# A change to a kernel

A Trainium2 kernel in raw Bass. Each change is traced through the code before it is run; then its result is given, and at the end why.

## The inputs

From the reference program:

~~~python
D_MODEL = 1024
BATCH = 1
SEQ = 512
DEPTH = 1
DEC_BATCH = 8
DEC_SEQ = 4
PAST_LEN = 4096
PAGE_SIZE = 128
N_BRANCH = 4
BRANCH_W = D_MODEL // N_BRANCH
GDN_H = 4
GDN_DK = 64
GDN_DV = BRANCH_W // GDN_H
HG_H = 4
HG_DK = 64
HG_DV = BRANCH_W // HG_H
SSD_H = 8
SSD_P = BRANCH_W // SSD_H
SSD_N = 64
SSD_G = 2
ML_H = 4
ML_DK = 64
ML_DV = BRANCH_W // ML_H
CONV_K = 4
CHUNK = 64
D_FF = -(-8 * D_MODEL // (3 * 256)) * 256
EPS = 1e-6
NEG = -1e30
GDN_CONV_W = 2 * GDN_H * GDN_DK + GDN_H * GDN_DV
SSD_CONV_W = SSD_H * SSD_P + 2 * SSD_G * SSD_N
IN_SPLITS = (GDN_CONV_W, GDN_H * GDN_DV, GDN_H, GDN_H,
             HG_H * HG_DK, HG_H * HG_DK, HG_H * HG_DV, HG_H * HG_DV,
             SSD_H * SSD_P, SSD_CONV_W, SSD_H,
             ML_H * ML_DK, ML_H * ML_DK, ML_H * ML_DV, ML_H * ML_DV, ML_H, ML_H,
             N_BRANCH * D_MODEL)
kernel_name = 'hybrid_gdn_hgrn2_ssd_mlstm_step'
~~~

## The kernel

This version passes the check below. Parts that the changes do not touch are left out, as marked.

~~~python
from contextlib import ExitStack
import numpy as np
import concourse.bass as bass
from concourse import mybir
F32 = mybir.dt.float32
F32R = mybir.dt.float32r
U32 = mybir.dt.uint32
ALU = mybir.AluOpType
ACT = mybir.ActivationFunctionType
AX = mybir.AxisListType
P = 128
D = 1024
KD = D // P
T = 512
B0, C0, SCR = 5120, 8704, 11264
NB, ND = 8, 4
NS = NB * ND
TA = T + NS
HN = TA // 2
NT = T // P
# ... lines 21 to 25 left out
R = 4
SLOT = 2048
MIX_ORDER = [0, 1, 2, 9, 10, 4, 5, 6, 11, 12, 13]
EARLY = 2 * len(MIX_ORDER)
MIX_ORDER += [8, 14]
Z_ORDER = [3, 7]
GROUP_COLS = [0, 256, 512, 768, 1032, 1288, 1544, 1800, 2056, 2312, 2568, 2832, 3088, 3344, 3600]
C_GB, C_GA, C_DT, C_MI, C_MF, C_GATE = 1024, 1028, 2824, 3856, 3860, 3864
GQ, GK, GV, GZ, HQ, HF, HI, HG, SZ, SX, SB, SC, MQ, MK, MV, MO = 0, 2, 4, 6, 8, 10, 12, 14, 16, 18, 20, 21, 22, 24, 26, 28
BR = [GV, GV + 1, HI, HI + 1, SX, SX + 1, MV, MV + 1]
CONV_G, CONV_S = [0, 1, 2, 3, 4, 5], [18, 19, 20, 21]
R_G, R_S, R_M, NR, R_I, R_B = 4, 32, 64, 96, 96, 100
# ... lines 38 to 43 stand in the diff
LAG = 8
PIECE = KF // 2 * P
M_GATE = len(Z_TILES)
# ... lines 47 to 51 left out
V_ADAB, V_N1, V_N2, V_NF, V_GCW, V_GCB, V_SCW, V_SCB, V_1 = 0, 48, 56, 64, 72, 96, 102, 118, 122
V_SN, V_GN, V_HN, V_MN, V_2 = 122, 124, 125, 126, 127
# ... lines 54 to 74 left out
class Chain:
    def __init__(self, sem, stages):
        self.sem, self.stages = sem, stages
        self.at = {(t, name): n for n, (t, name, _) in enumerate(stages)}
    def begin(self, eng, t, name):
        n = self.at[(t, name)]
        if n:
            eng.wait_ge(self.sem, n)
    def after(self, eng, t, name):
        eng.wait_ge(self.sem, self.at[(t, name)] + 1)
# ... lines 85 to 168 left out
READ_OF = {g: (u, part) for (u, part), g in RESULT.items()}
# ... lines 170 to 201 left out
def cost(name, engine, t=0):
# ... lines 203 to 208 left out
def shared_order(chains):
    free = {"pe": 0.0, "dve": 0.0, "act": 0.0}
    at = {c: 0 for c in chains}
    when = {}
    ready = {c: 0.0 for c in chains}
    out, unit, part_, evac = [], 0, 0, []
# ... lines 215 to 219 left out
    while unit < UNITS or any(at[c] < len(chains[c]) for c in chains):
# ... lines 221 to 278 left out
        elif c == "x":
# ... lines 280 to 286 left out
            if part_ == PARTS[kind]:
                unit, part_ = unit + 1, 0
# ... lines 289 to 298 left out
def trunk(nc, A, O):
    ctx = ExitStack()
    with ctx:
        ctx.enter_context(nc.allow_non_contiguous_dma(reason="state vectors, a few KB"))
        def sb(name, shape):
            return ctx.enter_context(nc.sbuf_tensor(name, shape, F32))
        def sem(name):
            return ctx.enter_context(nc.semaphore(name))
        ps = ctx.enter_context(nc.psum_tensor("ps", [P, 8, 512], F32))
        cst = sb("cst", [P, K_N])
        vt = sb("vt", [P, V_2])
        mod = sb("mod", [P, 6 * KD, NB + 1])
        coef = sb("coef", [P, KD, NB + 1])
        rstd = sb("rstd", [P, TA])
# ... lines 313 to 337 left out
        guards = [nc.sbuf_tensor(name, shape, F32) for name, shape in twice]
        ring, hT, pj, scr, _ = (g.__enter__() for g in guards)
        for g in reversed(guards):
            g.__exit__(None, None, None)
        ring_parts, hT_parts, pj_parts, scr_parts, h_hi = (ctx.enter_context(nc.sbuf_tensor(name + "_parts", shape, F32R)) for name, shape in twice)
# ... lines 343 to 345 left out
        ada_rows = part(4744, 2048)
        cT = part(C0 - 256, KD * 32).rearrange("p (k b) -> p k b", b=32)
        xT0 = part(0, KD * TA).rearrange("p (k n) -> p k n", n=TA)
# ... lines 349 to 352 left out
        vrow = part(4488, 2 * P).rearrange("p (a c) -> p a c", a=2)
# ... lines 354 to 373 left out
        h_lo = hT_parts[:, :, :]
        w_hi, w_lo = ([scr_parts[:, B0 + (2 * e + q) * PIECE:B0 + (2 * e + q + 1) * PIECE] for e in range(2)] for q in range(2))
        def mix_weights(i, e):
            n, c = load_of[("mixer", i // 2)], i % 2
            return (b[:, n % R, :].rearrange("p (k c) -> p k c", k=KD)[:, 4 * e:4 * e + 4, c * P:(c + 1) * P] for b in (ring, ring_parts))
        last_tile = 2 * len(MIX_ORDER) - 1
        def mix_hi(i, e):
            b = wx_hi[:, e, :] if i % 2 == 0 or i == last_tile else pj_parts[:, MO + e, 0:512]
            return b.rearrange("p (k c) -> p k c", c=P)
# ... lines 383 to 409 left out
        sum_groups = cst[:, K_SUM:K_SUM + NB + 1]
        b64 = cst[:, K_B64:K_B64 + P]
        ones = cst[:, K_ONE:K_ONE + P]
# ... lines 413 to 416 left out
        d_cst, d_vec, d_x, d_c, d_wsm, d_row, d_hist, d_st = (sem(n) for n in
            ("d_cst", "d_vec", "d_x", "d_c", "d_wsm", "d_row", "d_hist", "d_st"))
        d_q = {n: sem(f"d_q_{n}") for n in ("gdn", "hgrn", "ssd", "mlstm")}
        d_wb = [sem("d_wb0"), sem("d_wb1")]
        d_xout, d_xin = sem("d_xout"), sem("d_xin")
        d_tail_g, d_tail_s = sem("d_tail_g"), sem("d_tail_s")
        w_split_hi, w_split = sem("w_split_hi"), sem("w_split")
        w_done = sem("w_done")
        gate_read = sem("gate_read")
        act_hi, act_split = sem("act_hi"), sem("act_split")
        normed = sem("normed")
        high_done = sem("high_done")
        z_ready, rows_out = sem("z_ready"), sem("rows_out")
        q_out = {n: sem(f"q_out_{n}") for n in ("ssd", "gdn", "hgrn", "mlstm")}
        x_split_hi, x_split, x_half = sem("x_split_hi"), sem("x_split"), sem("x_half")
        h_split_hi, h_split = sem("h_split_hi"), sem("h_split")
        rms_ready, branch_ready = sem("rms_ready"), sem("branch_ready")
        merged = sem("merged")
        squared, summed = sem("squared"), sem("summed")
# ... lines 436 to 451 stand in the diff
        hgrn = Chain(hgrn_s, [s for t in (PRE, *PAIRS) for s in hgrn_stages(t)])
        rest = Chain(rest_s, [s for t in (PRE, *tiles) for s in ssd_stages(t)] + [s for t in tiles for s in mlstm_stages(t)])
        order = shared_order({"g": gdn.stages, "h": hgrn.stages, "s": rest.stages})
        mid = [("mod2", "dve")]
        for n in range(4):
            mid += [(f"o_sq{n}", "dve"), (f"o_ss{n}", "pe"), (f"o_rs{n}", "act")]
# ... lines 458 to 470 stand in the diff
                window.append(("mixer", v // 2))
            if kind == "mix":
                last_unit[("mixer", v // 2)] = RESULT[(u, 3)]
            if kind == "ada":
                for e in range(2):
                    load_of[("ada2", 2 * v + e)] = len(window)
                    window.append(("ada2", 2 * v + e))
                    last_unit[("ada2", 2 * v + e)] = RESULT[(u, 1)]
        tiles_before = {"wout": 0, "ffa": 8, "ffb": 30}
        def landed(eng, slot, n):
            if isinstance(n, int):
                eng.wait_ge(w_in_slot[slot], 32 * (n // R + 1))
            else:
                eng.wait_ge(w_in_slot[slot], n * (32 // R) + (32 - slot * (32 // R)))
        block = ctx.enter_context(nc.Block())
        @block.sync
        def _(sp):
# ... lines 488 to 490 left out
            sp.dma_start(xtok(pj), A["x_prompt"][0].rearrange("(a p) d -> p a d", p=P)).then_inc(d_x, 16)
            sp.dma_start(xstok(pj), A["x_sample"].rearrange("b t d -> (b t) d")).then_inc(d_x, 16)
            def kp(name):
                return A[name][0].rearrange("(k p) c -> p k c", p=P)
            def load(kind, slot, idx):
                full = ring[:, slot, :]
                if kind in ("ada1", "ada2", "mixer", "z", "wout"):
                    src = kp({"ada1": "ada_w", "ada2": "ada_w", "mixer": "w_in", "z": "w_in", "wout": "w_out"}[kind])
# ... lines 499 to 505 stand in the diff
                elif kind == "gate":
                    dst = full.rearrange("p (k e c) -> p k e c", k=KD, e=2)
                    for e in range(2):
                        c0 = C_GATE + (2 * (idx % 2) + e) * D + idx // 2 * P
                        sp.dma_start(dst[:, :, e, :], kp("w_in")[:, :, c0:c0 + P]).then_inc(w_in_slot[slot], 16)
                elif kind == "ffa":
                    dst = full.rearrange("p (k e c) -> p k e c", k=KD, e=2)
                    for e in range(2):
                        sp.dma_start(dst[:, :, e, :], kp("ffn_w_in")[:, :, bass.ds(idx * P + e * FF, P)]).then_inc(w_in_slot[slot], 16)
                else:
                    dst = full[:, 0:11 * P].rearrange("p (k c) -> p k c", c=P)
                    e, d = idx
                    for k0, k1 in ((0, 6), (6, 11)):
                        sp.dma_start(dst[:, k0:k1, :], kp("ffn_w_out")[:, 11 * e + k0:11 * e + k1, bass.ds(d * P, P)]).then_inc(w_in_slot[slot], 16)
            def vectors():
                rows = lambda a, n: A[a].rearrange("o (r c) -> (o r) c", c=P)
                for name, at, n in (("ada_b", V_ADAB, 48), ("norm1_w", V_N1, 8), ("norm2_w", V_N2, 8),
                                    ("gdn_conv_b", V_GCB, 6), ("ssd_conv_b", V_SCB, 4)):
                    sp.dma_start(vrow[at:at + n, 0, :], rows(name, n)).then_inc(d_vec, 16)
                sp.dma_start(vrow[V_NF:V_NF + 8, 0, :], A["final_norm_w"].rearrange("(r c) -> r c", c=P)).then_inc(d_vec, 16)
                sp.dma_start(vrow[V_GCW:V_GCW + 24, 0, :], A["gdn_conv_w"].rearrange("o k (r c) -> (o k r) c", c=P)).then_inc(d_vec, 16)
                sp.dma_start(vrow[V_SCW:V_SCW + 16, 0, :], A["ssd_conv_w"].rearrange("o k (r c) -> (o k r) c", c=P)).then_inc(d_vec, 16)
                sp.dma_start(vrow[0:2, 1, :], rows("ssd_norm_w", 2)).then_inc(d_vec, 16)
                for n, name in enumerate(("gdn_norm_w", "hg_norm_w", "ml_norm_w")):
                    for h in range(2):
                        sp.dma_start(vrow[2 + n:3 + n, 1, h * DK:(h + 1) * DK], A[name]).then_inc(d_vec, 16)
                sp.dma_start(hrow[0:1, 256:264], A["ssd_d"]).then_inc(d_vec, 16)
# ... lines 533 to 544 stand in the diff
            for at, name, c in ((R_G, "gdn_dt_bias", 0), (R_S, "ssd_dt_bias", 0), (R_M, "ml_b_f", 0),
                                (R_G, "gdn_a_log", 1), (R_S, "ssd_a_log", 1), (R_M, "ml_b_i", 2)):
# ... lines 547 to 554 stand in the diff
                    sp.wait_ge(w_used, hidx + 1)
# ... lines 556 to 569 stand in the diff
                            for Qx, name, d in ((Q_g, "state_gdn", "gdn"), (Q_h, "state_hgrn", "hgrn")):
                                sp.dma_start(Qx[at, p], A[name][0, :, h].rearrange("b k v -> k b v")).then_inc(d_q[d], 16)
                            sp.dma_start(Q_n[at, p, :], A["state_mlstm_n"][0, :, h].rearrange("b k -> k b")).then_inc(d_q["mlstm"], 16)
# ... lines 573 to 575 left out
            rest.after(sp, NT, "s_statec")
# ... lines 577 to 580 left out
            def store(dst, src):
                sp.dma_start(dst, src).then_inc(stored, 16)
                stored_at[0] += 16
            def heads(dst, S):
                for p in range(2):
                    for q in range(2):
                        store(dst[2 * p + q], S[q * DK:(q + 1) * DK, p])
            def qheads(dst, S, name):
                for p in range(2):
                    for q in range(2):
                        sp.dma_start(dst[:, 2 * p + q].rearrange("b k v -> k b v"), S[q * DK:(q + 1) * DK, p]).then_inc(q_out[name], 16)
# ... lines 592 to 631 left out
            for idx in range(R):
                sp.wait_ge(w_split, M_GATE + 2 * (counts["gate"] - R + idx) + 2)
# ... lines 634 to 664 left out
        def _(pool):
# ... lines 666 to 674 left out
            for chain, name, tl, po, so, d in ((gdn, "g_tailc", g_tail, O[3], O[11], d_tail_g), (rest, "s_tailc", s_tail, O[6], O[14], d_tail_s)):
                chain.after(pool, PRE, name)
                pool.dma_start(po[0, 0], tl[NS - 3:NS, :]).then_inc(d, 16)
                for b in range(NB):
                    r0 = NS + ND * b + 1
                    pool.dma_start(so[0, b], tl[r0:r0 + 3, :]).then_inc(d, 16)
        @block.tensor
        def _(pe):
            def mm(out, lhsT, rhs, start=True, stop=True):
                return pe.matmul(out, lhsT, rhs, start=start, stop=stop, skip_group_check=True)
            def tr(out, in_):
                n = in_.shape[0]
                return pe.transpose(out, in_, ident[0:n, 0:n])
            pe.wait_ge(d_cst, 16)
            pre.begin(pe, 0, "ct")
# ... lines 690 to 725 stand in the diff
                    last = mm(ps[:, 4 + h, 0:HN], ones, pair_buf[d % 2][:, h * HN:(h + 1) * HN], d == 0, d == KD - 1)
                last.then_inc(summed, 1)
            def three(out, wh, wl, hi, lo, start, stop):
                mm(out, wh, hi, start, False)
                mm(out, wl, hi, False, False)
                return mm(out, wh, lo, False, stop)
            def unit_part(u, part_):
                kind, v = SEQUENCE[u]
                bank = part_ % 2 if kind == "mix" else 0 if kind == "ada" else 1
                if (part_ < 2 if kind == "mix" else part_ == 0) and BANK_FREE[(u, bank)]:
                    pe.wait_ge(x_read, BANK_FREE[(u, bank)])
                if kind == "mix":
                    e, h = part_ // 2, part_ % 2
                    if h == 0:
                        pe.wait_ge(x_split, 2 * v + e + 1)
# ... lines 741 to 747 stand in the diff
                        last.then_inc(x_half, 1)
# ... lines 749 to 755 stand in the diff
                        last = mm(ps[:, bank, c * 9:(c + 1) * 9], rstd[:, c * P:(c + 1) * P], sum_groups)
                if (u, part_) in RESULT:
                    last.then_inc(x_done, 1)
            def pick(h, n):
                return ident[0:NR, h:h + 1].to_broadcast([NR, n])
# ... lines 761 to 768 left out
            def tails(feats, hist, bank):
                for n in range(len(feats)):
                    tr(ps[:, bank + 1, 256 + n * 24:256 + (n + 1) * 24], hist[0:3 * NB, n * P:(n + 1) * P])
                for n, f in enumerate(feats):
                    last = tr(ps[0:2 * NS, bank + n // 4, (n % 4) * P:(n % 4 + 1) * P], pj[:, f, T - NS:TA])
# ... lines 774 to 1080 left out
            def hgrn_pe():
# ... lines 1082 to 1087 left out
                for t in PAIRS:
# ... lines 1089 to 1129 left out
                                col = j * P + p * DK
                                last = mm(ps[half(q), 6 + b, col:col + DK], S[half(q), p, :], f(hQ)[half(q), p, block(0, j, b)], False, j == 1 and p == 1)
                    last.then_inc(hgrn_s, 1)
# ... lines 1133 to 1139 stand in the diff
                        last = three(ps[:, 2 + h, 0:HN], wsm_hi[:, k, :], wsm_lo[:, k, :], h_hi[:, k, c], h_lo[:, k, c], k == 0, k == KD - 1)
                last.then_inc(rest_s, 1)
                yield
                for n in range(3):
                    rest.begin(pe, PRE, f"s_rcol{n}")
                    for t in range(2 * n, min(2 * n + 2, NT + 1)):
                        c0, w = t * P, (P if t < NT else NS)
                        for m, src in enumerate((RS(scr), RK(scr), Vr, RN(scr))):
                            last = tr(ps[0:w, 2 + t % 2, m * NR:(m + 1) * NR], src[0:NR, c0:c0 + w])
# ... lines 1149 to 1229 left out
                for t in range(NT + 1):
# ... lines 1231 to 1264 left out
                    else:
# ... lines 1266 to 1270 left out
                        outputs(t, 2, on, v(bD), S_n, Q_n[:, :, :].unsqueeze(3).to_broadcast([P, 2, NB, DK]), f(bQ), 256).then_inc(rest_s, 1)
# ... lines 1272 to 1336 left out
            for j in range(KD):
                if j >= 2:
                    pe.wait_ge(tile_read, tiles_before["wout"] + j - 1)
# ... lines 1340 to 1346 left out
            def ffa(idx, par):
                later = not isinstance(idx, int) or idx >= 2
                if later:
                    pe.wait_ge(tile_read, idx + (tiles_before["ffa"] - 1))
# ... lines 1351 to 1369 left out
            def ffb(d, par, kind):
                if kind == "later":
                    pe.wait_ge(tile_read, d + (tiles_before["ffb"] - 1))
# ... lines 1373 to 1376 left out
            for d in range(2):
                pe.wait_ge(tile_read, tiles_before["ffb"] + (d - 1))
# ... lines 1379 to 1384 left out
            def turn(t, bank, k0=0):
                w = P if t < NT else NS
                for k in range(k0, KD):
                    if t == 0:
                        pe.wait_ge(y_ready, k + 1)
                    last = tr(ps[0:w, bank + k // 4, (k % 4) * P:(k % 4 + 1) * P], xT[:, k, t * P:t * P + w])
# ... lines 1391 to 1394 left out
            pe.wait_ge(tile_read, tiles_before["ffb"] + KD)
# ... lines 1396 to 1398 left out
            for t in range(NT + 1):
                w = P if t < NT else NS
                last = mm(ps[0:w, 4, t:t + 1], rstd[0:1, t * P:t * P + w], ones[0:1, 0:1])
# ... lines 1402 to 1407 left out
        def _(act):
            pre.begin(act, 0, "silc")
# ... lines 1410 to 1426 stand in the diff
                act.activation(dst, src, ACT.Ln, scale=scale, bias=colp[:, 3:4])
                act.drain()
# ... lines 1429 to 1435 stand in the diff
                landed(act, n % R, n)
                user = i - 1 if i == last_tile else i - 2
                if user >= 0 and e == 0:
                    act.wait_ge(x_half, user + 1)
                elif user >= 0:
                    act.wait_ge(x_done, TILE_DONE[user])
# ... lines 1442 to 1453 stand in the diff
                u, part_ = READ_OF[g]
                kind, v = SEQUENCE[u]
                if kind == "mix":
                    f, h = 2 * MIX_ORDER[v // 2] + v % 2, part_ % 2
                    if f == SZ:
                        act.wait_ge(q_out["ssd"], 128)
                    act.activation(pj[:, f, h * HN:(h + 1) * HN], ps[:, h, 0:HN], ACT.Copy).then_inc(x_read, 1)
                elif kind == "ada":
                    act.activation(rstd[:, 0:512], ps[:, 0, :], ACT.Copy).then_inc(x_read, 1)
                else:
                    c0 = 16 + 4 * v
                    act.activation(mod[:, c0:c0 + 4, :].rearrange("p c b -> p (c b)"), ps[:, 1, 0:36], ACT.Copy).then_inc(x_read, 1)
            def gdn_act():
# ... lines 1467 to 1477 left out
                for t in PAIRS:
# ... lines 1479 to 1483 left out
                    act.activation(gT[0:w, 0:n4], ps[0:w, 4, 0:n4], ACT.Copy).then_inc(gdn_s, 1)
                    yield
                    for n in levels_of(t)[1:]:
                        gdn.begin(act, t, f"g_xc{n}")
                        act.activation(gX[0:w, 0:n4], ps[0:w, 4, 0:n4], ACT.Copy).then_inc(gdn_s, 1)
# ... lines 1489 to 1495 left out
                    else:
                        act.activation(g_sk[:, 0:2 * w], ps[:, 4, 0:2 * w], ACT.Copy).then_inc(gdn_s, 1)
                    yield
            def hgrn_act():
# ... lines 1500 to 1515 left out
                for f in range(2):
                    for name, x, src in ((f"h_ls{f}", a_, pj[:, HF + f, :]), (f"h_ln{f}", b_, b_)):
# ... lines 1518 to 1522 left out
                        act.activation(x, x, ACT.Ln, bias=1.0).then_inc(hgrn_s, 1)
# ... lines 1524 to 1535 left out
            def rest_act():
                rest.begin(act, PRE, "s_whi")
                act.wait_ge(d_wsm, 80)
                act.activation(wsm_hi, wsm, ACT.Copy).then_inc(rest_s, 1)
# ... lines 1540 to 1576 left out
            def high(m, at=None, n_at=None):
# ... lines 1578 to 1582 left out
                act.activation(hi, src, ACT.Copy).then_inc(w_split_hi, 1)
# ... lines 1584 to 1587 left out
            def z_out(m):
                act.wait_ge(w_done, m + 1)
                act.wait_ge(q_out[("gdn", "hgrn")[m // 2]], 64)
                act.activation(two(pj[:, Z_TILES[m], :]), ps[:, 2 * (m % 2):2 * (m % 2) + 2, 0:HN], ACT.Copy).then_inc(gate_read, 1)
            def gate_out(k):
# ... lines 1593 to 1595 left out
                act.activation(two(gates[k % len(gates)]), ps[:, 2 * (k % 2):2 * (k % 2) + 2, 0:HN], ACT.Sigmoid).then_inc(gate_read, 1)
            def merged_high(d):
                act.wait_ge(merged, d + 1)
                act.activation(m_hi[d], merged_t(pj, d), ACT.Copy).then_inc(act_hi, 1)
# ... lines 1600 to 1625 left out
            for k in range(3, 4 * KD):
                if k == GBUF.index(SB):
# ... lines 1628 to 1636 left out
            act.wait_ge(lin_done, 4 * KD - 3)
            merged_high(6)
            merged_high(7)
# ... lines 1640 to 1649 stand in the diff
                m = M_FFA + 2 * ((r + 1) % R) if not last else M_FFB
                for q in range(2):
                    at = i * 2 + (M_FFA + 2 + q)
                    high(m + q, at=at, n_at=i + (first["ffa"] + 1) if not last else None)
                    if q == 0:
                        act.wait_ge(w_done, i * 2 + (M_FFA + 1))
                        act.wait_ge(lin_read, i + (4 * KD - 1))
                        act.activation(two(pair_buf[e][:, :]), ps[:, 2 * e:2 * e + 2, 0:HN], ACT.Silu).then_inc(tile_read, 1)
# ... lines 1658 to 1661 left out
            for k in range(8):
                act.activation(f_hi[k], pj[:, 8 + k, :], ACT.Copy).then_inc(act_hi, 1)
            ff_act(KF - 1, 1, last=True)
            mid.after(act, 0, "ffac")
            for k in range(8, KF):
                act.activation(f_hi[k], pj[:, 8 + k, :], ACT.Copy).then_inc(act_hi, 1)
# ... lines 1668 to 1674 left out
            for t in range(NT + 1):
                w = P if t < NT else NS
                act.wait_ge(y_done, t + 1)
                act.activation(ytok(pj, t)[:, 0:512], ps[0:w, Y_BANK[t], :], ACT.Identity, scale=coef[0:w, 0, t:t + 1]).then_inc(y_act, 1)
        @block.vector
        def _(dve):
            MUL, ADD, SUB = ALU.mult, ALU.add, ALU.subtract
            def tt(out, a, b, op):
                r = dve.tensor_tensor(out, a, b, op)
                dve.drain()
                return r
            def ts(out, a, s1, s2, op0, op1=None):
                r = dve.tensor_scalar(out, a, s1, s2, op0, *([op1] if op1 is not None else []))
                dve.drain()
                return r
# ... lines 1690 to 1693 left out
            def cp(out, a):
                r = dve.tensor_copy(out, a)
                dve.drain()
                return r
            def done(chain):
                dve.drain().then_inc(chain.sem, 1)
# ... lines 1700 to 1704 left out
            dve.drain().then_inc(zeroed, 1)
            pre.begin(dve, 0, "ctc")
            dve.wait_ge(c_clear, 1)
# ... lines 1708 to 1734 stand in the diff
            def weights_low(i, e):
# ... lines 1736 to 1753 stand in the diff
                    wd = P * min(4, n - b)
                    dve.tensor_copy(tl[0:2 * NS, b * P:b * P + wd], ps[0:2 * NS, bank + b // 4, 0:wd])
                sp7 = spad.rearrange("p (f b k) -> p f b k", f=n, k=7)
                dve.tensor_copy(sp7[:, :, :, 0:3], ps[:, bank + 1, 256:256 + 24 * n].rearrange("p (f b k) -> p f b k", f=n, k=3))
                for m, f in enumerate(feats):
                    dve.tensor_copy(sp7[:, m, :, 3:7], pj[:, f, T:TA].rearrange("p (b t) -> p b t", t=ND))
            def conv(f, acc, hist7, w_, b_):
                sa = acc[:, T:TA].rearrange("p (b t) -> p b t", t=ND)
                dve.tensor_scalar(acc[:, 0:T], pj[:, f, 0:T], w_[3], b_, MUL, ADD)
                ts(sa, hist7[:, :, 3:7], w_[3], b_, MUL, ADD)
# ... lines 1764 to 1767 left out
            two = lambda b: b.rearrange("p (h n) -> p h n", h=2)
# ... lines 1769 to 1791 left out
            def rest_pre():
# ... lines 1793 to 1795 left out
                dve.tensor_tensor(wsm_lo, wsm, wsm_hi.bitcast(F32), SUB).then_inc(rest_s, 1)
# ... lines 1797 to 1924 left out
            def decays(t, w, D, bank, row, chain):
# ... lines 1926 to 1931 left out
                dve.tensor_tensor(D4, D4, neg(t).unsqueeze(1).to_broadcast([w, 4, l]), ADD).then_inc(chain.sem, 1)
# ... lines 1933 to 2013 left out
            def gdn_dve():
                yield from gdn_pre()
                for t in PAIRS:
# ... lines 2017 to 2045 left out
                    dve.tensor_tensor(D_, D_, neg(t).unsqueeze(1).to_broadcast([P, 8, DK]), ADD).then_inc(gdn_s, 1)
# ... lines 2047 to 2325 left out
            def low(m, at=None):
                _, src = piece(m)
                hi, lo = parts(m)
                dve.wait_ge(w_split_hi, (m if at is None else at) + 1)
                dve.tensor_tensor(lo, src, hi.bitcast(F32), SUB).then_inc(w_split, 1)
# ... lines 2331 to 2362 left out
            def merged_low(d):
                dve.wait_ge(act_hi, d + 1)
                dve.tensor_tensor(m_lo[d], merged_t(pj, d), m_hi[d].bitcast(F32), SUB).then_inc(act_split, 1)
            for k in range(4 * KD):
# ... lines 2367 to 2373 left out
                if k % 4 == 0:
                    dve.tensor_tensor(two(out), gate_t, lift, MUL).then_inc(lin_read, 1)
                    dve.drain()
                else:
                    dve.tensor_tensor(two(Rr[:, :]), gate_t, lift, MUL).then_inc(lin_read, 1)
# ... lines 2379 to 2412 left out
            dve.drain().then_inc(normed, 1)
            normalise(xT, 0)
            dve.wait_ge(high_done, 1)
            dve.tensor_tensor(h_lo[:, :, T:TA], hT[:, :, T:TA], h_hi[:, :, T:TA].bitcast(F32), SUB).then_inc(act_split, 1)
            for k in range(KD):
# ... lines 2418 to 2420 left out
                dve.scalar_tensor_tensor(out=h_lo[:, k, 0:T], in0=hT[:, k, 0:T], scalar=mod[:, 24 + k, 0:1],
                                         in1=h_hi[:, k, 0:T].bitcast(F32), op0=ADD, op1=SUB).then_inc(act_split, 1)
            def ff_dve(i, r, last=False):
# ... lines 2424 to 2427 left out
                dve.wait_ge(tile_read, i + (tiles_before["ffa"] + 1))
                dve.wait_ge(w_done, i * 2 + (M_FFA + 2))
                out = pj[:, 8 + i, :] if isinstance(i, int) else pj[:, bass.ds(i + 8, 1), :].rearrange("p o n -> p (o n)")
                dve.tensor_tensor(two(out), two(pair_buf[e][:, :]), ps[:, 4 + 2 * e:6 + 2 * e, 0:HN], MUL).then_inc(lin_read, 1)
# ... lines 2432 to 2434 left out
            def ff_low(k):
                dve.wait_ge(act_hi, KD + k + 1)
                dve.tensor_tensor(f_lo[k], pj[:, 8 + k, :], f_hi[k].bitcast(F32), SUB).then_inc(act_split, 1)
# ... lines 2438 to 2445 left out
            for d in range(KD):
# ... lines 2447 to 2452 left out
                dve.tensor_scalar(xT[:, d, :], xT[:, d, :], vt[:, V_NF + d:V_NF + d + 1], None, MUL).then_inc(y_ready, 1)
            mid.begin(dve, 0, "colc3")
            for t in range(NT + 1):
                w = P if t < NT else NS
                dve.tensor_copy(coef[0:w, 0, t:t + 1], ps[0:w, 4, t:t + 1])
            done(mid)
            for t in range(NT + 1):
# ... lines 2460 to 2465 stand in the diff
    return pj[:, :, :].rearrange("p a b -> p (a b)")[0:NS, NT * D:NT * D + D]
def ctok(pj):
    return pj[:, :, :].rearrange("p a b -> p (a b)")[:, NT * D + D:NT * D + 2 * D]
def ytok(pj, t):
    return pj[:, :, :].rearrange("p a b -> p (a b)")[0:(P if t < NT else NS), t * D:(t + 1) * D]
# ... lines 2471 to 2482 left out
_INS = ['x_prompt', 'x_sample', 'c_prompt', 'c_sample', 'state_gdn', 'state_gdn_conv', 'state_hgrn', 'state_ssd',
        'state_ssd_conv', 'state_mlstm_c', 'state_mlstm_n', 'state_mlstm_m', 'ada_w', 'ada_b', 'norm1_w', 'norm2_w', 'w_in',
# ... lines 2485 to 2504 left out
~~~

## The check

Each version is built for the chip and then run in the instruction-level simulator with its race detector on. The run must end, and the outputs must be finite and agree with the reference within bounds. A version can fail by a data race, a semaphore race, a deadlock, NaN or inf, wrong values, a read of memory that it has not written, or a refusal by the build. The simulator fills memory that was never written with NaN and refuses most reads of bytes that still belong to an earlier tile.

## Change 1, to the kernel above

~~~diff
--- before.py
+++ after.py
@@ -38,6 +38,7 @@
 T_G, T_S, T_M, NCOL = 0, 4, 12, 16
 LEVELS = [1, 2, 4, 8, 16, 32]
 Y_BANK = [6, 0, 2, 6, 0]
+ADA_ORDER = [0, 1, 4, 5, 2, 3, 6, 7]
 MERGED, MERGED_HI = [0, 1, 2, 3, 6, 7, 8, 9], [14, 15, 16, 17, 28, 29, 4, 5]
 GBUF = [10, 11, 24, 25, 20, 21]
 Z_TILES = [2 * g + c for g in Z_ORDER for c in range(2)]
@@ -436,16 +437,15 @@
         y_ready, y_done, y_act, y_dve = (sem(n) for n in ("y_ready", "y_done", "y_act", "y_dve"))
         w_in_slot = [sem(f"w_in_slot{n}") for n in range(R)]
         w_used = sem("w_used")
+        d_ada = [sem(f"d_ada{n}") for n in range(4)]
+        x_turned, x_copied, x_squared, x_summed, turned = (sem(n) for n in ("x_turned", "x_copied", "x_squared", "x_summed", "turned"))
         zeroed, c_clear = sem("zeroed"), sem("c_clear")
         x_done, x_read = sem("x_done"), sem("x_read")
         tile_read = sem("tile_read")
         lin_done, lin_read = sem("lin_done"), sem("lin_read")
         stored = sem("stored")
         pre_s, gdn_s, hgrn_s, rest_s, mid_s = sem("pre"), sem("gdn"), sem("hgrn"), sem("rest"), sem("mid")
-        pre = [("silc", "act"), ("ct", "pe"), ("ctc", "dve")]
-        for d in range(KD):
-            pre += [(f"x{d}", "pe"), (f"xc{d}", "act"), (f"sq{d}", "dve"), (f"ss{d}", "pe")]
-        pre += [("rs1", "act"), ("turn1", "pe"), ("mod1", "dve"), ("norm1", "act")]
+        pre = [("silc", "act"), ("ct", "pe"), ("ctc", "dve"), ("xc", "act"), ("rs1", "act"), ("norm1", "act")]
         pre = Chain(pre_s, [(0, n, e) for n, e in pre])
         tiles = range(NT + 1)
         gdn = Chain(gdn_s, [s for t in (PRE, *PAIRS) for s in gdn_stages(t)])
@@ -458,13 +458,13 @@
         mid += [("up", "pe"), ("upc", "dve"), ("ss2", "pe"), ("rs2", "act"), ("ffa", "pe"), ("ffac", "dve"), ("ss3", "pe"),
                 ("rs3", "act"), ("cols3", "pe"), ("colc3", "dve")]
         mid = Chain(mid_s, [(0, n, e) for n, e in mid])
-        phases = [("ada1", 8), ("window", len(MIX_ORDER) + 16), ("z", len(Z_ORDER)), ("gate", 16), ("wout", 4), ("ffa", 22), ("ffb", 16)]
+        phases = [("ada1", 4), ("window", len(MIX_ORDER) + 16), ("z", len(Z_ORDER)), ("gate", 16), ("wout", 4), ("ffa", 22), ("ffb", 16)]
         first, n = {}, 0
         for kind, count in phases:
             first[kind] = n
             n += count
         counts = dict(phases)
-        window, last_unit, load_of = [("ada1", n) for n in range(8)], {}, {}
+        window, last_unit, load_of = [("ada1", n) for n in range(4)], {}, {}
         for u, (kind, v) in enumerate(SEQUENCE):
             if kind == "mix" and v % 2 == 0:
                 load_of[("mixer", v // 2)] = len(window)
@@ -499,7 +499,7 @@
                     if kind in ("mixer", "z"):
                         c0 = GROUP_COLS[(MIX_ORDER if kind == "mixer" else Z_ORDER)[idx]]
                     else:
-                        c0 = idx * 256 + (2048 if kind == "ada2" else 0)
+                        c0 = {"ada1": ADA_ORDER[idx % 8] * 256, "ada2": 2048 + idx * 256}.get(kind, idx * 256)
                     dst = full.rearrange("p (k c) -> p k c", k=KD)
                     for h in range(2):
                         sp.dma_start(dst[:, 4 * h:4 * h + 4, :], src[:, 4 * h:4 * h + 4, bass.ds(c0, 256)]).then_inc(w_in_slot[slot], 16)
@@ -533,12 +533,22 @@
                 sp.dma_start(hrow[0:1, 0:256], A["hg_lb_logits"]).then_inc(d_vec, 16)
             def slot_of(kind, idx):
                 return (first[kind] + idx) % R
-            for idx in range(counts["ada1"]):
-                if idx == R:
-                    vectors()
-                if idx >= R:
-                    sp.wait_ge(w_used, idx - R + 1)
-                load("ada1", slot_of("ada1", idx), idx)
+            loads = window + [("z", n) for n in range(counts["z"])]
+            def ada_apart(idx):
+                dst = ada_piece(pj, idx).rearrange("p (k c) -> p k c", k=KD)
+                for h in range(2):
+                    sp.dma_start(dst[:, 4 * h:4 * h + 4, :], kp("ada_w")[:, 4 * h:4 * h + 4, bass.ds(ADA_ORDER[idx] * 256, 256)]).then_inc(d_ada[idx - R], 16)
+            for idx in range(R):
+                load("ada1", idx, idx)
+            vectors()
+            ada_apart(4)
+            ada_apart(5)
+            sp.wait_ge(w_used, 1)
+            load(loads[R][0], 0, loads[R][1])
+            ada_apart(6)
+            ada_apart(7)
+            sp.wait_ge(w_used, 2)
+            load(loads[R + 1][0], 1, loads[R + 1][1])
             sp.wait_ge(zeroed, 1)
             for at, c0, w in ((R_G, C_GA, 4), (R_S, C_DT, 8), (R_M, C_MF, 4), (R_B, C_GB, 4), (R_I, C_MI, 4)):
                 sp.dma_start(wsm[:, :, at:at + w], kp("w_in")[:, :, c0:c0 + w]).then_inc(d_wsm, 16)
@@ -547,8 +557,7 @@
                 w = A[name].shape[1]
                 sp.dma_start(colp[at:at + w, c:c + 1], A[name].rearrange("o h -> h o")).then_inc(d_row, 16)
             sp.dma_start(hrow[64:68, 0:NB * 5:5], A["state_mlstm_m"][0].rearrange("b h -> h b")).then_inc(d_st, 16)
-            loads = window + [("z", n) for n in range(counts["z"])]
-            for n in range(8, len(loads)):
+            for n in range(R + 2, len(loads)):
                 kind, idx = loads[n]
                 held, hidx = loads[n - R]
                 if held == "ada1":
@@ -556,14 +565,14 @@
                 else:
                     sp.wait_ge(x_done, last_unit[(held, hidx)] + 1)
                 load(kind, n % R, idx)
-                if n == 11:
-                    pre.after(sp, 0, "xc7")
+                if n == 7:
+                    pre.after(sp, 0, "xc")
                     sp.dma_start(x_out, part(0, KD * TA)).then_inc(d_xout, 16)
                     sp.dma_start(s_hist[0:3 * NB, :], A["state_ssd_conv"][0].rearrange("b k c -> (b k) c")).then_inc(d_hist, 16)
                     pre.after(sp, 0, "norm1")
                     sp.wait_ge(d_xout, 16)
                     sp.dma_start(g_hist[0:3 * NB, :], A["state_gdn_conv"][0].rearrange("b k c -> (b k) c")).then_inc(d_hist, 16)
-                if n == 14:
+                if n == 10:
                     for p in range(2):
                         for q in range(2):
                             at, h = slice(q * DK, (q + 1) * DK), 2 * p + q
@@ -690,36 +699,51 @@
             for k in range(KD):
                 last = tr(ps[:, 5, (NB + 1) * k:(NB + 1) * (k + 1)], ctok(pj)[0:NB + 1, k * P:(k + 1) * P])
             last.then_inc(pre_s, 1)
-            def ada_rows_of(out, slot):
+            def ada_rows_of(out, w):
                 for k in range(KD):
                     g = k % 4
-                    last = mm(out[32 * g:32 * g + 32], cT[:, k, :], ring[:, slot, k * 256:(k + 1) * 256], k < 4, k >= 4)
+                    last = mm(out[32 * g:32 * g + 32], cT[:, k, :], w[:, k * 256:(k + 1) * 256], k < 4, k >= 4)
                 return last
             def turn_rows(b):
                 pe.wait_ge(rows_out, b + 1)
-                for c in range(4 * b, 4 * b + 4):
-                    mm(ps[:, 2, c * 9:(c + 1) * 9], ada_rows[:, c * P:(c + 1) * P], sum_groups)
+                for c in range(ADA_CHUNK[b], ADA_CHUNK[b] + 4):
+                    last = mm(ps[:, 2 + b // 2, c * 9:(c + 1) * 9], ada_rows[:, c * P:(c + 1) * P], sum_groups)
+                return last
+            def first_rows(j):
+                if j < R:
+                    landed(pe, j, j)
+                    w = ring[:, j, :]
+                else:
+                    pe.wait_ge(d_ada[j - R], 32)
+                    w = ada_piece(pj, j)
+                ada_rows_of(ps[:, (2, 3, 6, 7)[j // 2], j % 2 * 256:j % 2 * 256 + 256], w).then_inc(w_used, 1)
+            def first_squares(d):
+                pe.wait_ge(x_squared, d + 1)
+                for h in range(2):
+                    last = mm(ps[:, 4 + h, 0:HN], ones, hT[:, d, h * HN:(h + 1) * HN], d == 0, d == KD - 1)
+                return last
             pe.wait_ge(d_x, 32)
             pre.after(pe, 0, "ctc")
             for d in range(KD):
-                pre.begin(pe, 0, f"x{d}")
+                if d >= 2:
+                    pe.wait_ge(x_copied, d - 1)
                 for a in range(NT):
-                    tr(ps[:, 0, a * P:(a + 1) * P], xtok(pj)[:, a, d * P:(d + 1) * P])
-                tr(ps[:, 1, 0:NS], xstok(pj)[:, d * P:(d + 1) * P]).then_inc(pre_s, 1)
-                landed(pe, d % R, d)
-                ada_rows_of(ps[:, (2, 3, 6, 7)[d // 2], d % 2 * 256:d % 2 * 256 + 256], d % R).then_inc(w_used, 1)
-                pre.begin(pe, 0, f"ss{d}")
-                for h in range(2):
-                    last = mm(ps[:, 4 + h, 0:HN], ones, hT[:, d, h * HN:(h + 1) * HN], d == 0, d == KD - 1)
-                last.then_inc(pre_s, 1)
-                if d in (4, 6):
-                    turn_rows(d // 2 - 2)
+                    tr(ps[:, 6 * (d % 2), a * P:(a + 1) * P], xtok(pj)[:, a, d * P:(d + 1) * P])
+                tr(ps[:, 6 * (d % 2) + 1, 0:NS], xstok(pj)[:, d * P:(d + 1) * P]).then_inc(x_turned, 1)
+                if d:
+                    first_squares(d - 1)
+                if d in (1, 3, 5, 6):
+                    first_rows((1, 3, 5, 6).index(d))
+            first_squares(KD - 1).then_inc(x_summed, 1)
+            turn_rows(0)
+            turn_rows(1)
+            pe.wait_ge(d_vec, 16 * 17)
+            tr(ps[:, 2, 256:256 + V_1], vrow[0:V_1, 0, :])
+            tr(ps[:, 2, 256 + V_1:256 + V_2], vrow[0:V_2 - V_1, 1, :]).then_inc(turned, 1)
+            for j in range(R, 2 * R):
+                first_rows(j)
             turn_rows(2)
-            turn_rows(3)
-            pe.wait_ge(d_vec, 16 * 17)
-            pre.begin(pe, 0, "turn1")
-            tr(ps[:, 1, 0:V_1], vrow[0:V_1, 0, :])
-            tr(ps[:, 1, V_1:V_2], vrow[0:V_2 - V_1, 1, :]).then_inc(pre_s, 1)
+            turn_rows(3).then_inc(turned, 1)
             def sum_squares(d, n):
                 pe.wait_ge(squared, n + d + 1)
                 for h in range(2):
@@ -741,7 +765,7 @@
                     wh, (_, wl) = mix_hi(v, e), mix_weights(v, e)
                     for k in range(4 * e, 4 * e + 4):
                         if v == 0 and h == 0:
-                            pe.wait_ge(h_split, k + 2)
+                            pe.wait_ge(h_split, tile_count(k))
                         c = slice(h * HN, (h + 1) * HN)
                         last = three(ps[:, bank, 0:HN], wh[:, k % 4, :], wl[:, k % 4, :], h_hi[:, k, c], h_lo[:, k, c], k == 0, k == KD - 1)
                     if part_ == 1:
@@ -749,7 +773,7 @@
                 elif kind == "ada":
                     n = load_of[("ada2", 2 * v + part_)]
                     landed(pe, n % R, n)
-                    last = ada_rows_of(ps[:, bank, part_ * 256:(part_ + 1) * 256], n % R)
+                    last = ada_rows_of(ps[:, bank, part_ * 256:(part_ + 1) * 256], ring[:, n % R, :])
                 else:
                     pe.wait_ge(x_read, ADA_READ[v])
                     for c in range(4):
@@ -1133,7 +1157,7 @@
                     yield
             def rest_pe():
                 rest.begin(pe, PRE, "s_w")
-                pe.wait_ge(h_split, KD + 1)
+                pe.wait_ge(h_split, KD + 2)
                 for h in range(2):
                     c = slice(h * HN, (h + 1) * HN)
                     for k in range(KD):
@@ -1410,17 +1434,17 @@
             act.wait_ge(d_c, 32)
             act.activation(ctok(pj)[0:NB + 1, :], ctok(pj)[0:NB + 1, :], ACT.Silu).then_inc(pre_s, 1)
             def ada_out(b):
-                act.activation(ada_rows[:, b * 512:(b + 1) * 512], ps[:, (2, 3, 6, 7)[b], :], ACT.Copy).then_inc(rows_out, 1)
+                act.wait_ge(w_used, 2 * b + 2)
+                act.activation(ada_rows[:, ADA_CHUNK[b] * P:ADA_CHUNK[b] * P + 512], ps[:, (2, 3, 6, 7)[b], :], ACT.Copy).then_inc(rows_out, 1)
             for d in range(KD):
-                if d in (3, 5, 7):
-                    act.wait_ge(w_used, d - 1)
-                    ada_out((d - 3) // 2)
-                pre.begin(act, 0, f"xc{d}")
-                act.activation(xT0[:, d, 0:T], ps[:, 0, :], ACT.Copy)
-                act.activation(xT0[:, d, T:TA], ps[:, 1, 0:NS], ACT.Copy)
-                act.drain().then_inc(pre_s, 1)
-            act.wait_ge(w_used, KD)
-            ada_out(3)
+                if d in (5, 7):
+                    ada_out((d - 5) // 2)
+                act.wait_ge(x_turned, d + 1)
+                act.activation(xT0[:, d, 0:T], ps[:, 6 * (d % 2), :], ACT.Copy)
+                act.activation(xT0[:, d, T:TA], ps[:, 6 * (d % 2) + 1, 0:NS], ACT.Copy)
+                act.drain().then_inc(x_copied, 1)
+            pre.begin(act, 0, "xc")
+            act.drain().then_inc(pre_s, 1)
             def rsqrt(chain, name, dst, src, scale):
                 chain.begin(act, 0, name)
                 act.wait_ge(zeroed, 2)
@@ -1429,7 +1453,6 @@
                 act.activation(dst, dst, ACT.Exp, scale=-0.5)
                 act.drain().then_inc(chain.sem, 1)
             two = lambda b: b.rearrange("p (h n) -> p h n", h=2)
-            rsqrt(pre, "rs1", two(rstd[:, :]), ps[:, 4:6, 0:HN], 1.0 / D)
             def weights_high(i, e):
                 raw, _ = mix_weights(i, e)
                 n = load_of[("mixer", i // 2)]
@@ -1442,12 +1465,18 @@
                 act.activation(mix_hi(i, e), raw, ACT.Copy).then_inc(x_split_hi, 1)
             for e in range(2):
                 weights_high(0, e)
+            act.wait_ge(x_summed, 1)
+            rsqrt(pre, "rs1", two(rstd[:, :]), ps[:, 4:6, 0:HN], 1.0 / D)
+            ada_out(2)
+            for k in range(KD):
+                if k % 4 == 0:
+                    act.wait_ge(normed, tile_count(k) - 1)
+                    act.activation(h_hi[:, k:k + 4, T:TA], hT[:, k:k + 4, T:TA], ACT.Copy).then_inc(h_split_hi, 1)
+                act.wait_ge(normed, tile_count(k))
+                act.activation(h_hi[:, k, 0:T], hT[:, k, 0:T], ACT.Identity, bias=mod[:, k, 0:1]).then_inc(h_split_hi, 1)
+                if k == 1:
+                    ada_out(3)
             pre.begin(act, 0, "norm1")
-            act.wait_ge(normed, 1)
-            act.activation(h_hi[:, :, T:TA], hT[:, :, T:TA], ACT.Copy).then_inc(h_split_hi, 1)
-            for k in range(KD):
-                act.wait_ge(normed, k + 2)
-                act.activation(h_hi[:, k, 0:T], hT[:, k, 0:T], ACT.Identity, bias=mod[:, k, 0:1]).then_inc(h_split_hi, 1)
             act.drain().then_inc(pre_s, 1)
             def read_group(g):
                 act.wait_ge(x_done, g + 1)
@@ -1640,10 +1669,10 @@
             for j in range(KD):
                 high(M_WOUT + j + 2)
             rsqrt(mid, "rs2", two(rstd[:, :]), ps[:, 4:6, 0:HN], 1.0 / D)
-            act.wait_ge(normed, KD + 2)
+            act.wait_ge(normed, KD + 3)
             act.activation(h_hi[:, :, T:TA], hT[:, :, T:TA], ACT.Copy).then_inc(high_done, 1)
             for k in range(KD):
-                act.wait_ge(normed, KD + k + 3)
+                act.wait_ge(normed, KD + k + 4)
                 act.activation(h_hi[:, k, 0:T], hT[:, k, 0:T], ACT.Identity, bias=mod[:, 24 + k, 0:1]).then_inc(high_done, 1)
             def ff_act(i, r, last=False):
                 e = r % 2
@@ -1708,27 +1737,23 @@
             cp(cT[:, :, 0:NB + 1], ps[:, 5, 0:KD * (NB + 1)].rearrange("p (k b) -> p k b", b=NB + 1))
             done(pre)
             for d in range(KD):
-                pre.begin(dve, 0, f"sq{d}")
-                dve.tensor_tensor(hT[:, d, :], xT0[:, d, :], xT0[:, d, :], MUL).then_inc(pre_s, 1)
+                dve.wait_ge(x_copied, d + 1)
+                dve.tensor_tensor(hT[:, d, :], xT0[:, d, :], xT0[:, d, :], MUL).then_inc(x_squared, 1)
             def ada_bias(c0, c1):
                 return vt[:, V_ADAB + c0:V_ADAB + c1].unsqueeze(2).to_broadcast([P, c1 - c0, 9])
-            for e in range(2):
-                raw, lo = mix_weights(0, e)
-                dve.wait_ge(x_split_hi, e + 1)
-                dve.tensor_tensor(lo, raw, mix_hi(0, e).bitcast(F32), SUB).then_inc(x_split, 1)
-            pre.begin(dve, 0, "mod1")
-            cp(vt[:, :], ps[:, 1, 0:V_2])
-            tt(mod[:, 0:16, :], ps[:, 2, 0:144].rearrange("p (c b) -> p c b", b=9), ada_bias(0, 16), ADD)
-            done(pre)
-            def coefficients(w0, c0):
-                ts(coef[:, :, :], mod[:, c0 + KD:c0 + 2 * KD, :], 1.0, None, ADD)
-                tt(coef[:, :, :], coef[:, :, :], vt[:, w0:w0 + KD].unsqueeze(2).to_broadcast([P, KD, 9]), MUL)
-            def normalise_samples(x, c0):
-                hs = hT[:, :, T:TA]
+            def first_modulation(k0):
+                for c in (k0, KD + k0):
+                    tt(mod[:, c:c + 4, :], ps[:, 2 + k0 // 4, c * 9:(c + 4) * 9].rearrange("p (c b) -> p c b", b=9), ada_bias(c, c + 4), ADD)
+                coefficients(V_N1, 0, k0, k0 + 4)
+            def coefficients(w0, c0, a=0, b=KD):
+                ts(coef[:, a:b, :], mod[:, c0 + KD + a:c0 + KD + b, :], 1.0, None, ADD)
+                tt(coef[:, a:b, :], coef[:, a:b, :], vt[:, w0 + a:w0 + b].unsqueeze(2).to_broadcast([P, b - a, 9]), MUL)
+            def normalise_samples(x, c0, a=0, b=KD):
+                hs = hT[:, a:b, T:TA]
                 h4 = hs.rearrange("p k (b t) -> p k b t", t=ND)
-                tt(hs, x[:, :, T:TA], rstd[:, T:TA].unsqueeze(1).to_broadcast([P, KD, NS]), MUL)
-                tt(h4, h4, coef[:, :, 1:9].unsqueeze(3).to_broadcast([P, KD, NB, ND]), MUL)
-                dve.tensor_tensor(h4, h4, mod[:, c0:c0 + KD, 1:9].unsqueeze(3).to_broadcast([P, KD, NB, ND]), ADD)
+                tt(hs, x[:, a:b, T:TA], rstd[:, T:TA].unsqueeze(1).to_broadcast([P, b - a, NS]), MUL)
+                tt(h4, h4, coef[:, a:b, 1:9].unsqueeze(3).to_broadcast([P, b - a, NB, ND]), MUL)
+                dve.tensor_tensor(h4, h4, mod[:, c0 + a:c0 + b, 1:9].unsqueeze(3).to_broadcast([P, b - a, NB, ND]), ADD)
             def normalise(x, k):
                 dve.scalar_tensor_tensor(out=hT[:, k, 0:T], in0=x[:, k, 0:T], scalar=coef[:, k, 0:1], in1=rstd[:, 0:T],
                                          op0=MUL, op1=MUL).then_inc(normed, 1)
@@ -1736,18 +1761,27 @@
                 raw, lo = mix_weights(i, e)
                 dve.wait_ge(x_split_hi, 2 * i + e + 1)
                 dve.tensor_tensor(lo, raw, mix_hi(i, e).bitcast(F32), SUB).then_inc(x_split, 1)
-            coefficients(V_N1, 0)
-            normalise_samples(xT0, 0)
-            dve.drain().then_inc(normed, 1)
-            normalise(xT0, 0)
-            dve.wait_ge(h_split_hi, 1)
-            dve.tensor_tensor(h_lo[:, :, T:TA], hT[:, :, T:TA], h_hi[:, :, T:TA].bitcast(F32), SUB).then_inc(h_split, 1)
-            for k in range(KD):
-                if k + 1 < KD:
-                    normalise(xT0, k + 1)
-                dve.wait_ge(h_split_hi, k + 2)
-                dve.scalar_tensor_tensor(out=h_lo[:, k, 0:T], in0=hT[:, k, 0:T], scalar=mod[:, k, 0:1],
-                                         in1=h_hi[:, k, 0:T].bitcast(F32), op0=ADD, op1=SUB).then_inc(h_split, 1)
+            dve.wait_ge(turned, 1)
+            cp(vt[:, :], ps[:, 2, 256:256 + V_2])
+            first_modulation(0)
+            for e in range(2):
+                weights_low(0, e)
+            pre.after(dve, 0, "rs1")
+            for k0 in (0, 4):
+                if k0:
+                    dve.wait_ge(turned, 2)
+                    first_modulation(k0)
+                normalise_samples(xT0, 0, k0, k0 + 4)
+                dve.drain().then_inc(normed, 1)
+                normalise(xT0, k0)
+                dve.wait_ge(h_split_hi, tile_count(k0) - 1)
+                dve.tensor_tensor(h_lo[:, k0:k0 + 4, T:TA], hT[:, k0:k0 + 4, T:TA], h_hi[:, k0:k0 + 4, T:TA].bitcast(F32), SUB).then_inc(h_split, 1)
+                for k in range(k0, k0 + 4):
+                    if k < k0 + 3:
+                        normalise(xT0, k + 1)
+                    dve.wait_ge(h_split_hi, tile_count(k))
+                    dve.scalar_tensor_tensor(out=h_lo[:, k, 0:T], in0=hT[:, k, 0:T], scalar=mod[:, k, 0:1],
+                                             in1=h_hi[:, k, 0:T].bitcast(F32), op0=ADD, op1=SUB).then_inc(h_split, 1)
             def tail_copies(feats, bank, tl, spad):
                 n = len(feats)
                 for b in range(0, n, 4):
@@ -2460,6 +2494,12 @@
                 w = P if t < NT else NS
                 dve.wait_ge(y_done, t + 1)
                 dve.tensor_scalar(ytok(pj, t)[:, 512:1024], ps[0:w, Y_BANK[t] + 1, :], coef[0:w, 0, t:t + 1], None, MUL).then_inc(y_dve, 1)
+ADA_CHUNK = [0, 8, 4, 12]
+def tile_count(k):
+    return k + 2 + k // 4
+def ada_piece(pj, idx):
+    at = NT * D + 2 * D + (idx - R) * SLOT
+    return pj[:, :, :].rearrange("p a b -> p (a b)")[:, at:at + SLOT]
 def xtok(pj):
     return pj[:, :, :].rearrange("p a b -> p (a b)")[:, 0:NT * D].rearrange("p (a d) -> p a d", d=D)
 def xstok(pj):
~~~

### Trace

1. Hunks in order.
- `ADA_ORDER` is added. Nine semaphores are added: `d_ada` x4, `x_turned`, `x_copied`, `x_squared`, `x_summed`, `turned`.
- The `pre` chain shrinks to silc, ct, ctc, xc, rs1, norm1 (indices 0..5).
- `ada1` goes from 8 to 4 ring loads, so `window` starts with 4. `c0` goes through `ADA_ORDER`.
- SP loads four ring pieces, four pieces into `pj` (`ada_piece`), and n=4,5 early. The special points 11 and 14 become 7 and 10.
- PE: x transposes alternate banks 0/1 and 6/7, row products use banks 2, 3, 6, 7, and turned rows use banks 2 and 3. Vector transposes go to bank 2 from column 256. Split waits become `tile_count(k)` and `KD + 2`.
- ACT: `ada_out` waits internally, `weights_high(0)` precedes rs1, and the high split runs in two halves. Mid `normed` waits rise by 1.
- DVE: modulation, coefficients, samples and low split run in two halves. Helpers are added at module level.

2. Column order. `ADA_ORDER` puts pieces 0,1 at columns 0..511 (chunks 0-3), 2,3 at 1024 (8-11), 4,5 at 512 (4-7) and 6,7 at 1536 (12-15). `ADA_CHUNK = [0, 8, 4, 12]` agrees. `turn_rows(0)` and `(1)` fill bank 2 columns 0..35 and 72..107. `first_modulation(0)` reads c=0 and c=8 there. Rows 2 and 3 fill bank 3 columns 36..71 and 108..143, read with c=4 and 12. For ada2, `2048 + idx * 256` is the old value. The dict evaluates `ADA_ORDER[idx % 8]` eagerly even for `wout`, which needs an integer idx. The `wout` load call is left out. With only four such loads, nothing printed makes it symbolic.

3. Transpose banks. d=0 writes 0/1, d=1 writes 6/7, and d=2 waits `x_copied` 1, after ACT's drain of d=0. d=7 waits 6, which covers d=5 in banks 6/7. Does `first_rows(4)` into bank 6 meet ACT's copy of d=7? PE passed `first_squares(7)`, waiting `x_squared` 8. DVE reached that after `x_copied` 8, whose increment rides on a drain. Ordered.

4. Row banks. Pieces 0,1 go to bank 2. ACT at d=5 waits `w_used` 2 and reads bank 2 while PE can only be on banks 3, 4/5 or 0/1/6/7. `ada_out(1)` at d=7 waits 4 and reads bank 3. `turn_rows(0)` re-enters bank 2 after `rows_out` 1, and `turn_rows(2)` enters bank 3 after 3. The vector transposes at bank 2 columns 256..382 overwrite piece 1's rows, already read. The start flag for piece 1 clears bits of piece 0's finished group; the Trainium skill's PSUM page says that only bits are cleared, not data. DVE reads bank 2 after `turned` 1, when PE moves on to banks 6, 7 and then 3. `first_modulation(4)` waits `turned` 2.

5. Can ACT and PE block each other early? ACT d=5 needs PE's d=3 row product, which needs `x_squared` 3 and ring piece 1. ACT d=7 needs PE d=6, which waits `x_copied` 5 and `x_squared` 6; ACT has given 7. PE's `turn_rows(0)` and `(1)` need `rows_out` 2, already issued before ACT's last copy. No cycle there.

6. Later ordering. ACT waits on n=4 landing: `landed(act, 0, 4)` is 64, from two 32-increment pieces, and SP issues it after `w_used` 1. rs1 waits `x_summed`, attached to the last squares matmul. `ada_out(2)` waits `w_used` 6, with `d_ada` 0 and 1 loaded unconditionally. At k=1 ACT waits `normed` 3. DVE gives 1 (drain), 2 (tile 0), and 3 after `h_split_hi` 1. `ada_out(3)` waits `w_used` 8; PE needs `rows_out` 3 only after pieces 6,7. SP's `ada_apart(6)` needs only `w_used` 1. Then `rows_out` 4, `turned` 2 and the second DVE half follow. This runs through.

7. Counts. The first half yields 1..5. The second half yields 6 for samples, 7..10 for tiles. `tile_count(0)`=2, (3)=5, (4)=7, (7)=10, and `tile_count(4)-1`=6. The final `h_split` and `normed` are 10 = KD+2. Mid waits `KD + 3` and `KD + k + 4` match the shift. `rest_pe` waits 10. Are there other absolute waits on these semaphores? None is printed.

8. `pre` increments: silc 1, ct 2, ctc 3, xc 4, rs1 5, norm1 6. `pre.after(dve, 0, "rs1")` waits 5, so DVE cannot overwrite `hT` before PE's squares read it, nor read an unwritten `rstd`. The later ada result copy into `rstd` comes after ACT waited `normed` 10. Tile 7's `normalise` has completed by then.

9. In-place low split. `h_lo` aliases `hT`. DVE overwrites tile k only after `h_split_hi` for k. Sample columns of half 4..7 are written after half 0..3 is consumed, in separate tiles. The raw reads of `normalise` output follow ACT's semaphore, which itself followed `normed`, so the same-engine hazard is covered. `coef` and `mod` halves are drained inside `tt`/`ts`. `weights_low(0, e)` overwrites ring slot 0 after `x_split_hi`.

10. `ada_piece` ranges: at = 4096 + 2048 = 6144, up to 14336 for piece 7. Buffer `pj` is 30 x 544 = 16320 wide, so it is in bounds. `ctok` ends at 6144. `mix_hi` for odd tiles starts at 28*544 = 15232, clear. Projection results reach `pj` after `x_done`, behind all PE row products.

11. Do the state loads touch the pieces? The `q_out` guards suggest that states sit in tiles 6, 7 and 14-17, and 14-17 overlap pieces 4 and 5. They load at n=10, after n=8 waited for the first window occupant's `x_done` and n=7 waited norm1. norm1 follows `ada_out(3)`, which needed `w_used` 8. Closed.

12. `s_hist` now loads at n=7 after xc with only `w_used` 4 known, where formerly `w_used` was 8. If it lay in `pj` 6144..14336 or over `cT`, it would race with pieces 4-7. Its address is left out. The wait on the last x copy would fit a home in the token area, below the pieces, but no printed line proves it.

13. `wx_hi` is now written before pieces 4-7 are consumed. Its address is left out too. All `pj` tiles except the state tiles and Z tiles get results while `wx_hi` is live, which points outside `pj`. Over `cT` stays unverified.

14. Ring reuse. n=4 waits `w_used` 1, n=5 waits 2, and the loop gives n=6 3 and n=7 4. The phase shift by 4 keeps every slot modulo 4, and `landed` counts follow n. SP sends 17 vector DMAs before anything that waits on PE, so `d_vec` 272 arrives.

15. Weighing. Banks, counts and the deadlock chain all close. The riskiest new access is PE's read of `ada_piece` in `pj`. It is filled behind `pe.wait_ge(d_ada[j - R], 32)` and protected from state loads by the norm1 wait at n=7. The residue is the unseen addresses of `s_hist` and `wx_hi`. A pass is expected.

Verdict before the run: it passes the check (chance of passing: 80 in 100).

### Result

The version passed the check. It also gave the right result on a Trainium2 chip.

## Why change 1 passed

A near version failed with a data race:

~~~text
PsumBankConflict: PSUM bank conflict (core 0): PE WRITE(ps) and the earlier DVE READ(ps) both use PSUM bank 2, partitions 0-31, and nothing orders them: the earlier instruction is DVE instruction #16 and engine PE is only synchronized with DVE instructions through #13.
Prior Instruction I-9891 : DVE TensorTensor out=[dt.float32@mod_set+72:[[432, 128], [1, 36]]] in=[dt.float32@ps_set+1096:[[4096, 128], [1, 36]], dt.float32@vt_set+8:[[127, 128], [1, 4], [0, 9]]] op=AluOpType.add 
[cut]
~~~

From that version to this one:

~~~diff
--- before.py
+++ after.py
@@ -708,5 +708,5 @@
                 pe.wait_ge(rows_out, b + 1)
                 for c in range(ADA_CHUNK[b], ADA_CHUNK[b] + 4):
-                    last = mm(ps[:, 2, c * 9:(c + 1) * 9], ada_rows[:, c * P:(c + 1) * P], sum_groups)
+                    last = mm(ps[:, 2 + b // 2, c * 9:(c + 1) * 9], ada_rows[:, c * P:(c + 1) * P], sum_groups)
                 return last
             def first_rows(j):
@@ -1744,5 +1744,5 @@
             def first_modulation(k0):
                 for c in (k0, KD + k0):
-                    tt(mod[:, c:c + 4, :], ps[:, 2, c * 9:(c + 4) * 9].rearrange("p (c b) -> p c b", b=9), ada_bias(c, c + 4), ADD)
+                    tt(mod[:, c:c + 4, :], ps[:, 2 + k0 // 4, c * 9:(c + 4) * 9].rearrange("p (c b) -> p c b", b=9), ada_bias(c, c + 4), ADD)
                 coefficients(V_N1, 0, k0, k0 + 4)
             def coefficients(w0, c0, a=0, b=KD):
~~~

The fragile place is PSUM bank 2 after `turned` reaches 1. DVE then runs `first_modulation(0)`, reading columns 0..35 and 72..107. PE goes on through pieces 4 to 7 to `turn_rows(2)`, whose wait `pe.wait_ge(rows_out, b + 1)` asks for 3. That count comes from ACT's `ada_out(2)`, which needs `w_used` 6 and `x_summed`, and neither follows DVE's modulation read. So nothing holds PE back from DVE.

The line that keeps it right is `ps[:, 2 + b // 2, ...]`. Chunks of `turn_rows(2)` and `turn_rows(3)` go to bank 3, which ACT finished reading before `rows_out` 2. DVE reads bank 3 only after `dve.wait_ge(turned, 2)`.

The near version kept all four in bank 2. Its message names a DVE read at `ps_set+1096`, that is 1024 + 72, written to `mod_set+72`: the c = 8 half of `first_modulation(0)`. The PE write is likely from `turn_rows(2)`, as the message does not give it. Its columns start at 36, disjoint from the read, yet the conflict goes by bank and partitions. The Trainium skill's PSUM page states that rule: two engines in one bank and quadrant collide even at disjoint columns. The missing order comes from the code and the message.

The trace in hindsight. The forecast was right. Step 4 decided it: DVE reads bank 2 "when PE moves on to banks 6, 7 and then 3". It did not add that PE does not wait for that DVE read before `turn_rows(2)`, so the bank split alone protects it there, and step 15 ranked `ada_piece` as riskier. Step 13 is false in "except the state tiles": group 8 stands before 14 in `MIX_ORDER`, so tiles 16 and 17 receive results while `wx_hi` still serves tiles 24 and 25 of the order. Steps 12 and 13 rested on left-out addresses, step 10's 30-tile width on an unprinted shape, step 11 partly on inferred state addresses, and step 6's n=4 on an unprinted `SEQUENCE`. The simulator pass settles the `s_hist` and `wx_hi` doubts for its race check; the chip run gave the right result.

To carry over. When one batch of PSUM results is split into halves so that a reader can start early, check that the later half's matmuls either use another bank or quadrant or wait for that reader; disjoint columns of one bank and quadrant do not separate two engines.
